# A change to a kernel

A Trainium2 kernel in raw Bass. Each change is traced through the code before it is run; then its result is given, and at the end why.

## The inputs

From the reference program:

~~~python
D_MODEL = 2048
BATCH = 1
SEQ = 256
DEPTH = 1
DEC_BATCH = 8
DEC_SEQ = 16
PAST_LEN = 128
CHUNK = 64
HEAD_DIM = 128
FOX_HEADS = 8
FOX_WIDTH = FOX_HEADS * HEAD_DIM
GDN_HEADS = 8
GDN_DK = 128
GDN_DV = 128
GDN_QK_WIDTH = GDN_HEADS * GDN_DK
GDN_V_WIDTH = GDN_HEADS * GDN_DV
GDN_CONV_CH = 2 * GDN_QK_WIDTH + GDN_V_WIDTH
CONV_W = 4
MIX_WIDTH = FOX_WIDTH + GDN_V_WIDTH
IN_SPLITS = (FOX_WIDTH, FOX_WIDTH, FOX_WIDTH, FOX_HEADS,
             GDN_QK_WIDTH, GDN_QK_WIDTH, GDN_V_WIDTH, GDN_HEADS, GDN_HEADS, GDN_V_WIDTH)
IN_COLS = sum(IN_SPLITS)
QBLK = 128
D_FF = ((8 * D_MODEL + 3 * 256 - 1) // (3 * 256)) * 256
DEEPNORM_ALPHA = (2 * DEPTH) ** 0.25
DEEPNORM_BETA = (8 * DEPTH) ** -0.25
FGATE_BIAS_MEAN = 2.0
DT_MIN = 0.001
DT_MAX = 0.1
LN_EPS = 1e-5
RMS_EPS = 1e-6
L2_EPS = 1e-6
kernel_name = 'hybrid_fox_gdn_streaming_encoder_step'
~~~

The reference program's inputs, by name, type and shape:

~~~text
x_prompt: float32 [1, 256, 2048]
x_sample: float32 [8, 16, 2048]
cache_fox_k: float32 [1, 8, 128, 8, 128]
cache_fox_v: float32 [1, 8, 128, 8, 128]
cache_fox_logf: float32 [1, 8, 128, 8]
state_gdn: float32 [1, 8, 8, 128, 128]
state_gdn_conv: float32 [1, 8, 3, 3072]
ln_in_g: float32 [2048]
ln_in_b: float32 [2048]
w_in: float32 [1, 2048, 7192]
fox_f_bias: float32 [1, 8]
fox_norm_w: float32 [1, 128]
gdn_conv_w: float32 [1, 4, 3072]
gdn_a_log: float32 [1, 8]
gdn_dt_bias: float32 [1, 8]
gdn_norm_w: float32 [1, 128]
w_out: float32 [1, 2048, 2048]
ln_mix_g: float32 [1, 2048]
ln_mix_b: float32 [1, 2048]
ffn_w_gate: float32 [1, 2048, 5632]
ffn_w_up: float32 [1, 2048, 5632]
ffn_w_down: float32 [1, 5632, 2048]
ln_ffn_g: float32 [1, 2048]
ln_ffn_b: float32 [1, 2048]
~~~

## The kernel

This version passes the check below. Parts that the changes do not touch are left out, as marked.

~~~python
from contextlib import ExitStack
import numpy as np
import concourse.bass as bass
from concourse import mybir
F32 = mybir.dt.float32
F32R = mybir.dt.float32r
I32 = mybir.dt.int32
ALU = mybir.AluOpType
ACT = mybir.ActivationFunctionType
AX = mybir.AxisListType.X
P = 128
D = 2048
TT = 3
TOK = TT * P
HEADS = 8
HD = 128
NB = 8
NQ = 16
DFF = 5632
KD = D // P
CW = 512
# ... lines 22 to 27 left out
TAP = 4
# ... lines 29 to 47 left out
G_END = G_DN1 + NCB * NP_DN[1]
C_ID, C_ONE, C_LP, C_LS, C_UP, C_US = (P * n for n in range(6))
C_MP = 6 * P
# ... lines 51 to 56 stand in the diff
STORE_AT = 12
HIDDEN_AT = (4, 7, 10)
GDN_LEVEL = 23
C_BM = C_LV + LEVELS * P
NC = C_BM + NB
def constants():
    i = np.arange(P)
    row, col = i[:, None], i[None, :]
    same = row // NQ == col // NQ
# ... lines 66 to 71 left out
    c[:, C_US:C_US + P] = (row > col) & same
    c[:, C_MP + P:C_MP + 2 * P] = np.where(col <= row, 0, NEG)
# ... lines 74 to 80 stand in the diff
    def __init__(self, program):
        self.program, self.at = program, next(program)
# ... lines 83 to 85 left out
def encoder_layer(nc, x_prompt, x_sample, cache_k, cache_v, cache_logf, state_gdn, state_conv, ln_in_g, ln_in_b,
# ... lines 87 to 92 left out
    def sem(name):
        if name not in sems:
# ... lines 95 to 101 stand in the diff
    def gate_event(step):
        return sem(next(name for name, steps in GATE_STEPS.items() if step in steps))
    def gate_count(step):
        return next(steps.index(step) + 1 for steps in GATE_STEPS.values() if step in steps)
# ... lines 106 to 108 left out
    def sb(ctx, name, shape, dt=F32):
        return ctx.enter_context(nc.sbuf_tensor(name, shape, dt))
    with top:
# ... lines 112 to 118 left out
        cn = sb(top, "cn", [P, NC])
        bank = [top.enter_context(nc.psum_tensor(f"bank{n}", [P, 512], F32)) for n in range(8)]
        halves = raw[:].rearrange("p a c -> p (a c)")
        gb_last = (halves[:, 0:D], halves[:, D:2 * D])
        ident, ones = cn[:, C_ID:C_ID + P], cn[:, C_ONE:C_ONE + P]
# ... lines 124 to 138 left out
        def plain_parts(w, row, c0, slot, dmas=1):
            part = CW // dmas
# ... lines 141 to 253 left out
        def x_evac_act(act, r, norm):
            act.wait_ge(sem("x_ps"), ROUNDS * norm + r + 1)
            dst, src = x_evac(r, aT_hi)
            nc.scalar.activation(dst, src, ACT.Copy).then_inc(sem("x_high"), 1)
        def x_evac_dve(dve, r, norm):
            dve.wait_ge(sem("x_high"), ROUNDS * norm + r + 1)
            lo, src = x_evac(r, aT_lo)
            nc.vector.tensor_tensor(lo, src, x_evac(r, aT_hi)[0], ALU.subtract).then_inc(sem("x_low"), 1)
# ... lines 262 to 278 left out
        mid = ExitStack()
        with mid:
# ... lines 281 to 283 left out
            work_b = sb(mid, "work_b", [P, 2 * NB * HD])
            gb = (work_a[:, 0:D], work_b[:, 0:D])
# ... lines 286 to 292 stand in the diff
            eL = sb(mid, "eL", [P, 2 + NB, HEADS])
            beta = sb(mid, "beta", [P, TT, HEADS])
# ... lines 295 to 300 stand in the diff
            with ExitStack() as ctx:
                wg = sb(ctx, "wg", [P, KD, 24])
# ... lines 303 to 316 left out
                cwraw = sb(ctx, "cwraw", [TAP * 24, P])
# ... lines 318 to 320 left out
                def gates_pe(pe):
# ... lines 322 to 327 left out
                    last.then_inc(gate_event("st_ps"), 1)
                    pe.wait_ge(gate_event("wg_low"), gate_count("wg_low"))
# ... lines 330 to 334 left out
                    last.then_inc(gate_event("g_ps"), 1)
                    yield 20
                    pe.wait_ge(gate_event("gT"), gate_count("gT"))
                    for t in range(TT):
                        last = nc.tensor.transpose(bank[4][:, t * 24:t * 24 + 24], gT[:, t * P:(t + 1) * P],
                                                   ident[0:24, 0:24])
# ... lines 341 to 346 stand in the diff
                        for j, (l, r) in enumerate(pairs):
                            ins = nc.tensor.matmul(sums_ps[:, col:col + r.free_size()], l, r,
# ... lines 349 to 356 left out
                    for t in range(2):
                        sums(S_TP + 8 * t, [(ones, gl[:, t, :])])
# ... lines 359 to 370 stand in the diff
                    nc.scalar.activation(wg_hi[:], wg[:], ACT.Copy).then_inc(gate_event("wg_high"), 1)
                    nc.scalar.activation(ea[:], alog[:], ACT.Exp).then_inc(gate_event("ea"), 1)
                    yield 17
                    act.wait_ge(gate_event("g_ps"), gate_count("g_ps"))
                    nc.scalar.activation(gT[:], bank[3][0:24, 0:TOK], ACT.Copy).then_inc(gate_event("gT"), 1)
                    yield 20
                    act.wait_ge(gate_event("mag"), gate_count("mag"))
                    nc.scalar.activation(mag[:], mag[:], ACT.Exp, scale=-1.0).then_inc(gate_event("emag"), 1)
                    act.wait_ge(gate_event("emag"), gate_count("emag"))
                    nc.scalar.activation(mag[:], mag[:], ACT.Ln, bias=1.0).then_inc(gate_event("lnmag"), 1)
                    nc.scalar.activation(beta[:], gate[:, :, 16:24], ACT.Tanh, scale=0.5).then_inc(gate_event("tanhb"), 1)
                    yield 30
                    act.wait_ge(gate_event("sums"), gate_count("sums"))
                    nc.scalar.activation(eG[:], sums_ps[:, S_G:S_G + 24].rearrange("p (t h) -> p t h", t=TT), ACT.Exp)
                    nc.scalar.activation(eR[:], sums_ps[:, S_R:S_R + 24].rearrange("p (t h) -> p t h", t=TT), ACT.Exp)
                    nc.scalar.activation(eL[:], sums_ps[:, S_TP:S_CC].rearrange("p (t h) -> p t h", h=HEADS), ACT.Exp)\
                        .then_inc(gate_event("exps"), 1)
                def gates_dve(dve):
                    yield 0
                    dve.wait_ge(gate_event("wg_high"), gate_count("wg_high"))
                    nc.vector.tensor_tensor(wg_lo[:], wg[:], wg_hi[:], ALU.subtract).then_inc(gate_event("wg_low"), 1)
                    dve.wait_ge(gate_event("st_ps"), gate_count("st_ps"))
                    for j in range(2):
# ... lines 394 to 399 stand in the diff
                    link(dve, nc.vector.tensor_tensor(
                        gate[:], bank[4][:, 0:72].rearrange("p (t c) -> p t c", t=TT), bias, ALU.add))
                    link(dve, nc.vector.tensor_scalar(gate[:, :, 0:8], gate[:, :, 0:8], -1.0, None, ALU.mult))
                    nc.vector.scalar_tensor_tensor(out=mag[:], in0=gate[:, :, 0:16], scalar=-1.0,
                                                   in1=gate[:, :, 0:16], op0=ALU.mult, op1=ALU.max)\
                        .then_inc(gate_event("mag"), 1)
                    yield 24
                    dve.wait_ge(gate_event("lnmag"), gate_count("lnmag"))
                    link(dve, nc.vector.scalar_tensor_tensor(out=soft[:], in0=gate[:, :, 0:16], scalar=0.0,
                                                             in1=mag[:], op0=ALU.max, op1=ALU.add))
                    nc.vector.tensor_scalar(lf[:], soft[:, :, 0:8], -1.0, None, ALU.mult).then_inc(gate_event("lf_ready"), 1)
                    dve.wait_ge(gate_event("ea"), gate_count("ea"))
# ... lines 412 to 414 left out
                    nc.vector.tensor_tensor(
                        glb[:], gl[:, 2, :].unsqueeze(1).broadcast_to([P, NB, HEADS]),
                        cn[:, C_BM:C_BM + NB].unsqueeze(2).broadcast_to([P, NB, HEADS]), ALU.mult)\
                        .then_inc(gate_event("gl_ready"), 1)
                    dve.wait_ge(gate_event("tanhb"), gate_count("tanhb"))
# ... lines 420 to 423 left out
                    dve.wait_ge(gate_event("exps"), gate_count("exps"))
# ... lines 425 to 431 left out
                    nc.vector.tensor_copy(ccache[:], sums_ps[:, S_CC:S_CC + 64].rearrange("p (b h) -> p b h", b=NB))
                    link(dve, nc.vector.tensor_reduce(tsum[:], tsel[:].rearrange("p b h -> p h b"), AX, ALU.add))
# ... lines 434 to 441 stand in the diff
                    load_gb(sp, gb, ln_in_g, ln_in_b)
                    sp.dma_start(x_res[:, 1, :], x_prompt[0, P:2 * P, :]).then_inc(sem("x_in1"), 16)
# ... lines 444 to 450 left out
                def start_pool(pool):
                    pool.dma_start(cn[:], const_in).then_inc(sem("consts"), 16)
# ... lines 453 to 472 left out
                    pool_wait(pool, gate_event("lf_ready"), gate_count("lf_ready"))
# ... lines 474 to 506 left out
                def start_pe(pe):
# ... lines 508 to 510 left out
                    gemm(pe, G_FOX, NP_IN, aT_hi, aT_lo, 0, 3 * HD, ACC, "acc", 0, first=True,
                         between=Course(gates_pe(pe)))
# ... lines 513 to 518 stand in the diff
                fbuf = sb(ctx, "fbuf", [P, TT, 3 * HD])
                kc, vc = (work_b[:, n * NB * HD:(n + 1) * NB * HD].rearrange("p (b c) -> p b c", b=NB) for n in (0, 1))
# ... lines 521 to 532 left out
                fo = sb(ctx, "fo", [P, TT, HD])
                fsq = sb(ctx, "fsq", [P, TT, HD])
# ... lines 535 to 546 stand in the diff
                    yield 2
                    pe.wait_ge(sem("f_buf"), TT * (h + 1))
# ... lines 549 to 588 left out
                    nc.tensor.transpose(b7[:, 0:P], sc[:, 2, 0:P], ident).then_inc(sem("f_pT_ps1"), 1)
# ... lines 590 to 601 left out
                    last.then_inc(sem("f_o_ps"), 1)
# ... lines 603 to 610 left out
                    def W(name):
                        act.wait_ge(sem(name), h + 1)
# ... lines 613 to 637 left out
                def fox_dve(dve, h):
                    def W(name):
                        dve.wait_ge(sem(name), h + 1)
                    own = [0]
                    def after(ins):
                        own[0] += 1
                        ins.then_inc(sem("f_own"), 1)
                        dve.wait_ge(sem("f_own"), F_OWN * h + own[0])
# ... lines 646 to 722 left out
                def fox_pool(pool):
# ... lines 724 to 726 left out
                    def store(h, last):
# ... lines 728 to 734 left out
                        if not last:
                            pool_wait(pool, sem("f_kcT_ps1"), h + 1)
                            load_cache(kc, cache_k, h + 1, "kc_in")
                            pool_wait(pool, sem("f_o_ps"), h + 1)
# ... lines 739 to 765 left out
            with ExitStack() as ctx:
                early = sb(ctx, "early", [P, 3 * SEG * (NQ + 3)])
                ext = early[:].rearrange("p (a s q) -> p a s q", a=3, s=SEG)
                A, B, T = (early[:, n * TOK:(n + 1) * TOK].rearrange("p (t c) -> p t c", t=TT) for n in range(3))
                cv = work_a[:, 0:3 * TOK].rearrange("p (a c) -> p a c", a=3)
                R, vn, oq = (cv[:, n, :].rearrange("p (t c) -> p t c", t=TT) for n in range(3))
                nq = work_a[:, 3 * TOK:].rearrange("p (a t c) -> p a t c", a=3, t=TT)
                ke = sb(ctx, "ke", [P, TT, HD])
                gT2 = sb(ctx, "g_kqT", [P, 2, TOK])
                dec = sb(ctx, "dec", [P, TT, P])
                go = dec
                U = sb(ctx, "U", [P, TT, P])
# ... lines 778 to 786 stand in the diff
                nrs = sb(ctx, "nrs", [P, 2, TT])
                npol = sb(ctx, "npol", [P, 2, TT])
                grs = sb(ctx, "grs", [P, TT])
                zg = gbuf[:, :, 0:HD]
                kTn, qTn = gT2[:, 0, :], gT2[:, 1, :]
                cvb = (b3, b4, b5)
                lv = [cn[:, C_LV + n * P:C_LV + (n + 1) * P] for n in range(LEVELS)]
                def n_tiles(level):
                    return TT if (1 << level) < NQ else 2
                def tl(x, t, c=P):
                    return x[:, t * c:(t + 1) * c]
                def gdn_pe(pe, h):
                    def W(name):
                        pe.wait_ge(sem(name), h + 1)
                    def L(name, n, per_head):
                        pe.wait_ge(sem(name), per_head * h + n)
                    yield 2
                    pe.wait_ge(sem("g_buf"), TT * (h + 1))
# ... lines 805 to 817 stand in the diff
                    yield 19
                    W("g_nq")
# ... lines 820 to 822 left out
                    W("g_nk")
                    for t in range(TT):
# ... lines 825 to 833 stand in the diff
                    for t in range(TT):
                        last = nc.tensor.matmul(tl(b7, t), tl(qTn, t), tl(kTn, t), start=True, stop=True)
# ... lines 836 to 908 stand in the diff
                        last = nc.tensor.transpose(tl(b6, t), go[:, t, :], ident)
                    last.then_inc(sem("g_oT_ps"), 1)
                def gdn_act(act, h):
                    def W(name):
                        act.wait_ge(sem(name), h + 1)
                    def L(name, n, per_head):
                        act.wait_ge(sem(name), per_head * h + n)
                    yield 2
                    for a in range(3):
                        yield 2 + a
                        L("g_raw_ps", a + 1, 3)
                        nc.scalar.activation(ext[:, a, :, 3:], cvb[a][:, 0:TOK].rearrange("p (s q) -> p s q", q=NQ),
                                             ACT.Copy).then_inc(sem("g_ext"), 1)
                        nc.scalar.activation(cv[:, a, :], cvb[a][:, 0:TOK], ACT.Copy,
                                             scale=cw[:, bass.ds((TAP - 1) * 24 + a * 8 + h, 1)])\
# ... lines 924 to 936 left out
                    for t in range(TT):
                        last = nc.scalar.activation(nq[:, 0, t, :], tl(b6, t), ACT.Copy, scale=nrs[:, 0, t:t + 1])
# ... lines 939 to 963 stand in the diff
                    W("g_S1_ps")
                    nc.scalar.activation(S1[:], b4[:, 0:P], ACT.Copy).then_inc(sem("g_S1"), 1)
                    yield 48
                    W("g_oT_ps")
                    nc.scalar.activation(mixT_hi[:, bass.ds(h + HEADS, 1), :], b6[:, 0:TOK].unsqueeze(1), ACT.Copy,
                                         scale=nwg2[:]).then_inc(sem("g_mix_hi"), 1)
                def gdn_dve(dve, h):
                    V = nc.vector
                    def W(name):
                        dve.wait_ge(sem(name), h + 1)
                    def L(name, n, per_head):
                        dve.wait_ge(sem(name), per_head * h + n)
                    own = [0]
                    def after(ins):
                        own[0] += 1
                        ins.then_inc(sem("g_own"), 1)
                        L("g_own", own[0], G_OWN)
# ... lines 981 to 988 stand in the diff
                        out = cv[:, a, :].rearrange("p (s q) -> p s q", q=NQ)
                        for r in range(TAP - 1):
                            w = cw[:, bass.ds(r * 24 + a * 8 + h, 1)]
                            ins = V.scalar_tensor_tensor(out=out, in0=ext[:, a, :, r:r + NQ], scalar=w, in1=out,
# ... lines 993 to 995 left out
                            else:
                                ins.then_inc(sem("g_sum"), 1)
# ... lines 998 to 1003 left out
                    for a, f in ((0, 1.0 * HD), (1, 1.0)):
                        ins = V.tensor_scalar(nss[:, a, :], nss[:, a, :], f, 4e-6 * f, ALU.mult, ALU.add)
# ... lines 1006 to 1008 left out
                    for t in range(TT):
                        ins = V.tensor_scalar(nq[:, 1, t, :], tl(b7, t), nrs[:, 1, t:t + 1], None, ALU.mult)
                    ins.then_inc(sem("g_nk"), 1)
                    yield 17
                    L("g_tok_ps", 3, 3)
                    for t in range(TT):
                        ins = V.tensor_scalar(nq[:, 2, t, :], tl(b3, t), col(bhalf, t), None, ALU.mult)
# ... lines 1016 to 1022 stand in the diff
                        m = C_MP if t < 2 else C_MS
                        ins = V.scalar_tensor_tensor(out=dec[:, t, :], in0=tl(b3, t), scalar=col(Gc, t),
                                                     in1=cn[:, m + P:m + 2 * P], op0=ALU.add, op1=ALU.add)
                    ins.then_inc(sem("g_decin"), 1)
                    W("g_dec"), W("g_kk_ps")
                    for t in range(TT):
                        ins = V.scalar_tensor_tensor(out=A[:, t, :], in0=tl(b6, t), scalar=col(beta, t),
                                                     in1=dec[:, t, :], op0=ALU.mult, op1=ALU.mult)
                    after(ins)
                    after(V.tensor_tensor(B, A, lv[0].unsqueeze(1).broadcast_to([P, TT, P]), ALU.mult))
                    V.tensor_tensor(T, ident.unsqueeze(1).broadcast_to([P, TT, P]), B, ALU.subtract)\
# ... lines 1034 to 1063 stand in the diff
                                           op0=ALU.mult, op1=ALU.add)
                    V.tensor_scalar(oq[:, 1, :], b5[:, P:2 * P], col(eG, 1), None, ALU.mult).then_inc(sem("g_R1"), 1)
                    yield 41
                    W("g_v1_ps")
# ... lines 1068 to 1075 stand in the diff
                    after(ins)
                    after(V.tensor_scalar(gss[:], gss[:], 1.0 / HD, 1e-6, ALU.mult, ALU.add))
                    rsqrt(grs[:], gss[:], pol[:], after)
                    W("g_zg")
                    for t in range(TT):
                        ins = V.scalar_tensor_tensor(out=go[:, t, :], in0=go[:, t, :], scalar=grs[:, t:t + 1],
                                                     in1=zg[:, t, :], op0=ALU.mult, op1=ALU.mult)
                    ins.then_inc(sem("g_o"), 1)
                    W("g_S2_ps"), W("g_S1")
# ... lines 1085 to 1093 stand in the diff
                                           scalar=nwg2[:], in1=mixT_hi[:, bass.ds(h + HEADS, 1), :], op0=ALU.mult,
                                           op1=ALU.subtract).then_inc(sem("g_mix"), 1)
# ... lines 1096 to 1101 left out
                def gdn_pool(pool, h):
                    G = nc.gpsimd
                    def W(name):
                        pool_wait(pool, sem(name), h + 1)
# ... lines 1106 to 1118 left out
                    for b in range(NB):
                        pool.dma_start(
                            o_cs[0, b].rearrange("r (a g c) -> r a g c", a=3, c=HD)[:, :, bass.ds(h, 1), :]
                            .rearrange("r a o c -> r a (o c)"),
                            gbuf[(b + 1) * NQ - 3:(b + 1) * NQ, 2, 0:3 * HD].rearrange("p (a c) -> p a c", a=3))\
# ... lines 1124 to 1139 stand in the diff
                def store_state(eng, h):
                    eng.wait_ge(sem("g_state"), h + 2)
# ... lines 1142 to 1151 left out
                def gdn_sp(sp):
# ... lines 1153 to 1171 left out
                    sp.wait_ge(sem("g_mix"), HEADS + 1)
                    load_gb(sp, gb, ln_mix_g[0], ln_mix_b[0])
                    sp.wait_ge(sem("g_rows_out"), 16 * (NB + 1) * HEADS)
# ... lines 1175 to 1196 left out
                def out_evac(dve, blk, c, t, scale):
                    wait_acc(dve, "acc", blk, t, G_OUT_FOX + NP_HALF * (blk - 2 * HEADS + 1))
                    xs = x_res[:, t, bass.ds(c * CW, CW)]
                    nc.vector.scalar_tensor_tensor(out=xs, in0=xs, scalar=scale, in1=bank[t][:, :], op0=ALU.mult,
                                                   op1=ALU.add).then_inc(sem("acc_free"), 1)
# ... lines 1202 to 1207 stand in the diff
                    for n in range(NCB * NP_HALF):
                        c, m = divmod(n, NP_HALF)
# ... lines 1210 to 1221 left out
                def gdn_stage_pe(pe):
# ... lines 1223 to 1229 left out
                    pe.wait_ge(sem("g_mix"), HEADS + 1)
# ... lines 1231 to 1254 left out
        with ExitStack() as ctx:
# ... lines 1256 to 1273 left out
            def hidden_pe(pe, j, last=False):
                for t in range(TT):
# ... lines 1276 to 1278 left out
                    for k in range(4):
                        ins = nc.tensor.transpose(bank[6 + t % 2][:, k * P:(k + 1) * P],
# ... lines 1281 to 1498 left out
~~~

## The check

Each version is built for the chip and then run in the instruction-level simulator with its race detector on. The run must end, and the outputs must be finite and agree with the reference within bounds. A version can fail by a data race, a semaphore race, a deadlock, NaN or inf, wrong values, a read of memory that it has not written, or a refusal by the build. The simulator fills memory that was never written with NaN and refuses most reads of bytes that still belong to an earlier tile.

## Change 1, to the kernel above

~~~diff
--- before.py
+++ after.py
@@ -51,6 +51,7 @@
 C_MS = C_MP + 2 * P
 C_LV = C_MS + 2 * P
 LEVELS = 7
+SAMPLE_LEVELS = 4
 F_OWN = 14
 G_OWN = 32
 GDN_TOK = (11, 14, 17)
@@ -74,7 +75,8 @@
     c[:, C_MS + P:C_MS + 2 * P] = np.where((col <= row) & same, 0, NEG)
     for n in range(LEVELS):
         s = 1 << n
-        c[:, C_LV + n * P:C_LV + (n + 1) * P] = (row // (2 * s) == col // (2 * s)) & (row // s % 2 == 1) & (col // s % 2 == 0)
+        below = (row // (2 * s) == col // (2 * s)) & (row // s % 2 == 1) & (col // s % 2 == 0)
+        c[:, C_LV + n * P:C_LV + (n + 1) * P] = below if n == 0 else below.T
     c[:, C_BM:C_BM + NB] = row // NQ == np.arange(NB)[None, :]
     return c
 class Course:
@@ -95,7 +97,7 @@
             sems[name] = top.enter_context(nc.semaphore(name))
         return sems[name]
     GATE_STEPS = {
-        "gates_pe": ("st_ps", "g_ps", "gate_ps", "sums", "cT_ps"),
+        "gates_pe": ("st_ps", "g_ps", "gate_ps", "sums"),
         "gates_act": ("wg_high", "ea", "gT", "emag", "lnmag", "tanhb", "exps"),
         "gates_dve": ("wg_low", "mag", "lf_ready", "gl_ready", "c_ready"),
     }
@@ -286,7 +288,6 @@
             gate = sb(mid, "gate", [P, TT, 24])
             cfox = sb(mid, "cfox", [P, TT, HEADS])
             ccache = sb(mid, "ccache", [P, NB, HEADS])
-            nGT = sb(mid, "nGT", [HEADS, TOK])
             Gc = sb(mid, "Gc", [P, TT, HEADS])
             eG = sb(mid, "eG", [P, TT, HEADS])
             eR = sb(mid, "eR", [P, TT, HEADS])
@@ -295,6 +296,7 @@
             bhalf = sb(mid, "bhalf", [P, TT, HEADS])
             nbe = sb(mid, "nbe", [P, TT, HEADS])
             cprev = sb(mid, "cprev", [P, 24, NB * 3])
+            parity = sb(mid, "parity", [P, 2])
             nwg = sb(mid, "nwg", [P, 1])
             nwg2 = sb(mid, "nwg2", [P, 1])
             gbuf = sb(mid, "gbuf", [P, TT, CW])
@@ -341,6 +343,7 @@
                     last.then_inc(gate_event("gate_ps"), 1)
                     yield 30
                     pe.wait_ge(gate_event("gl_ready"), gate_count("gl_ready"))
+                    nc.tensor.transpose(bank[4][:, 128:128 + TAP * 24], cwraw[:], ident[0:TAP * 24, 0:TAP * 24])
                     LP, LS = cn[:, C_LP:C_LP + P], cn[:, C_LS:C_LS + P]
                     UP, US = cn[:, C_UP:C_UP + P], cn[:, C_US:C_US + P]
                     def sums(col, pairs):
@@ -359,12 +362,6 @@
                     sums(S_TS, [(ones, glb[:].rearrange("p b h -> p (b h)"))])
                     sums(S_CC, [(LP, lc[:].rearrange("p b h -> p (b h)"))])
                     sums(S_CT, [(ones, lc[:].rearrange("p b h -> p (b h)"))]).then_inc(gate_event("sums"), 1)
-                    nc.tensor.transpose(bank[4][:, 128:128 + TAP * 24], cwraw[:], ident[0:TAP * 24, 0:TAP * 24])
-                    yield 38
-                    pe.wait_ge(gate_event("c_ready"), gate_count("c_ready"))
-                    for t in range(TT):
-                        last = nc.tensor.transpose(bank[7][0:HEADS, t * P:(t + 1) * P], Gc[:, t, :], ident)
-                    last.then_inc(gate_event("cT_ps"), 1)
                 def gates_act(act):
                     yield 0
                     act.wait_ge(sem("small"), 16 * 11)
@@ -394,6 +391,8 @@
                         nc.vector.tensor_copy(
                             cprev[:].rearrange("p (g c) r -> p c g r", g=2)[:, 6 * j:6 * j + 6],
                             bank[6 + j][:, 0:288].rearrange("p (c g r) -> p c g r", c=6, g=2))
+                    nc.vector.tensor_reduce(parity[:], cn[:, C_BM:C_BM + NB].rearrange("p (j a) -> p a j", a=2), AX,
+                                            ALU.add)
                     yield 20
                     dve.wait_ge(gate_event("gate_ps"), gate_count("gate_ps"))
                     bias = gbias[:].unsqueeze(1).broadcast_to([P, TT, 24])
@@ -434,8 +433,6 @@
                     nc.vector.tensor_tensor(cfox[:, 2, :], sums_ps[:, S_C + 16:S_C + 24], tsum[:], ALU.add)\
                         .then_inc(gate_event("c_ready"), 1)
                     yield 38
-                    dve.wait_ge(gate_event("cT_ps"), gate_count("cT_ps"))
-                    nc.vector.tensor_scalar(nGT[:], bank[7][0:HEADS, 0:TOK], -1.0, None, ALU.mult)
                     nc.vector.tensor_copy(cw[:], bank[4][:, 128:128 + TAP * 24])
                 def start_sp(sp):
                     sp.dma_start(x_res[:, 0, :], x_prompt[0, 0:P, :]).then_inc(sem("x_in0"), 16)
@@ -513,6 +510,12 @@
             b3, b4, b5, b6, b7 = bank[3:8]
             def tiles(ap, n=TT):
                 return ap.rearrange("p (t c) -> p t c", t=n)
+            def by_parity(x):
+                return x.rearrange("p (a x) -> p a x", a=2)[:, :, 0:P].rearrange("p a (j x) -> p a j x", j=4)[:, :, :, 0:NQ]
+            def of_parity(ps):
+                return ps.rearrange("p (j a i) -> p a j i", j=4, a=2)
+            def pairs():
+                return [(a, j, slice(32 * j, 32 * j + 32)) for a in range(2) for j in range(4)]
             def per_token(x, h, n=TT):
                 return x[:, 0:n, bass.ds(h, 1)].broadcast_to([P, n, HD])
             with ExitStack() as ctx:
@@ -535,12 +538,6 @@
                 fss = sb(ctx, "fss", [P, TT])
                 frs = sb(ctx, "frs", [P, TT])
                 qT, kT = qkT[:, 0, :], qkT[:, 1, :]
-                def by_parity(x):
-                    return x.rearrange("p (a x) -> p a x", a=2)[:, :, 0:P].rearrange("p a (j x) -> p a j x", j=4)[:, :, :, 0:NQ]
-                def of_parity(ps):
-                    return ps.rearrange("p (j a i) -> p a j i", j=4, a=2)
-                def pairs():
-                    return [(a, j, slice(32 * j, 32 * j + 32)) for a in range(2) for j in range(4)]
                 def fox_pe(pe, h):
                     def W(name):
                         pe.wait_ge(sem(name), h + 1)
@@ -778,9 +775,10 @@
                 qkd = sb(ctx, "qkd", [P, TT, P])
                 Z = qkd
                 qkdT = sb(ctx, "qkdT", [P, TT, P])
-                S, vm = (work_b[:, n * NB * HD:(n + 1) * NB * HD].rearrange("p (b c) -> p b c", b=NB) for n in (0, 1))
-                flat = work_b[:, NB * HD:]
-                ngh, ksT = flat[0:HEADS, 0:TOK], flat[:, 512:768].rearrange("p (a c) -> p a c", a=2)
+                S = work_b[:, 0:NB * HD].rearrange("p (b c) -> p b c", b=NB)
+                vm = work_b[:, NB * HD:NB * HD + 2 * HD].rearrange("p (a c) -> p a c", a=2)
+                kqm = work_b[:, NB * HD + 2 * HD:NB * HD + 2 * HD + 4 * (P + NQ)].rearrange("p (n c) -> p n c", n=2)
+                gcol = sb(ctx, "gcol", [P, TT])
                 S1 = sb(ctx, "S1", [P, HD])
                 gss = sb(ctx, "gss", [P, TT])
                 nss = sb(ctx, "nss", [P, 2, TT])
@@ -805,13 +803,15 @@
                     for a in range(3):
                         yield 2 + a
                         if a == 0:
-                            W("g_state"), W("g_mix")
+                            W("g_state")
                         for t in range(TT):
                             last = nc.tensor.transpose(tl(cvb[a], t), gbuf[:, t, a * HD:(a + 1) * HD], ident)
                         last.then_inc(sem("g_raw_ps"), 1)
                     for a, bk in enumerate((b6, b7, b3)):
                         yield GDN_TOK[a]
                         L("g_cv", a + 1, 3)
+                        if a == 0:
+                            W("g_mix")
                         for t in range(TT):
                             last = nc.tensor.transpose(tl(bk, t), tl(cv[:, a, :], t), ident)
                         last.then_inc(sem("g_tok_ps"), 1)
@@ -825,9 +825,10 @@
                         last = nc.tensor.transpose(tl(b5, t), nq[:, 1, t, :], ident)
                     last.then_inc(sem("g_kT_ps"), 1)
                     yield 21
-                    W("g_qT"), W("g_kT"), W("g_ngh"), W("g_nv")
-                    nc.tensor.matmul(b3[:, 0:TOK], ones[0:HEADS, :], ngh, start=True, stop=True)\
-                        .then_inc(sem("g_dec_ps"), 1)
+                    W("g_qT"), W("g_kT"), W("g_gcol"), W("g_nv")
+                    for t in range(TT):
+                        last = nc.tensor.transpose(tl(b3, t), gcol[:, t:t + 1].broadcast_to([P, P]), ident)
+                    last.then_inc(sem("g_dec_ps"), 1)
                     for t in range(TT):
                         last = nc.tensor.matmul(tl(b6, t), tl(kTn, t), tl(kTn, t), start=True, stop=True)
                     last.then_inc(sem("g_kk_ps"), 1)
@@ -836,73 +837,89 @@
                     last.then_inc(sem("g_qk_ps"), 1)
                     yield 22
                     pe.wait_ge(sem("g_S_in"), 16 * (h + 1))
-                    for b in range(NB):
-                        last = nc.tensor.matmul(b4[:, 0:2 * P].rearrange("p (a c) -> p a c", a=2)[:, :, b * NQ:(b + 1) * NQ],
-                                                S[:, b, :], gT2[:, :, 2 * P + b * NQ:2 * P + (b + 1) * NQ],
-                                                start=True, stop=True)
-                    last.then_inc(sem("g_ksT_ps"), 1)
+                    for n in range(2):
+                        for a, j, c in pairs():
+                            last = nc.tensor.matmul(b4[c, n * P:(n + 1) * P], kqm[:, n, a * P + 32 * j:a * P + 32 * j + 32],
+                                                    S[:, 2 * j + a, :], start=(a == 0), stop=(a == 1))
+                    last.then_inc(sem("g_ks_ps"), 1)
                     yield 24
                     W("g_T1")
-                    for t in range(TT):
-                        last = nc.tensor.transpose(tl(b5, t), T[:, t, :], ident)
-                    last.then_inc(sem("g_U1_ps"), 1)
+                    nc.tensor.transpose(tl(b5, 0), T[:, 0, :], ident).then_inc(sem("g_U1a_ps"), 1)
+                    for t in (1, 2):
+                        last = nc.tensor.transpose(tl(b6, t), T[:, t, :], ident)
+                    last.then_inc(sem("g_U1b_ps"), 1)
                     W("g_qkd")
                     for t in range(TT):
                         last = nc.tensor.transpose(tl(b3, t), qkd[:, t, :], ident)
                     last.then_inc(sem("g_qkdT_ps"), 1)
-                    W("g_ksT")
-                    for a in range(2):
-                        last = nc.tensor.transpose(b7[:, a * P:(a + 1) * P], ksT[:, a, :], ident)
-                    last.then_inc(sem("g_ks_ps"), 1)
                     for n in range(1, LEVELS):
                         yield GDN_LEVEL + 2 * n
-                        L("g_U", n, LEVELS), L("g_B", n, LEVELS - 1)
-                        for t in range(n_tiles(n)):
-                            last = nc.tensor.matmul(tl(b6, t), B[:, t, :], U[:, t, :], start=True, stop=True)
-                        last.then_inc(sem("g_Z_ps"), 1)
+                        L("g_Ua", n, LEVELS)
+                        if n == 1:
+                            W("g_oq2")
+                        nc.tensor.matmul(tl(b4, 0), A[:, 0, :], U[:, 0, :], start=True, stop=True)\
+                            .then_inc(sem("g_Za_ps"), 1)
                         if n > 1:
-                            for t in range(n_tiles(n)):
-                                last = nc.tensor.transpose(tl(b4, t), U[:, t, :], ident)
-                            last.then_inc(sem("g_T_ps"), 1)
+                            nc.tensor.transpose(tl(b5, 1), U[:, 0, :], ident).then_inc(sem("g_Ta_ps"), 1)
+                        L("g_Ub", n, LEVELS)
+                        for t in range(1, n_tiles(n)):
+                            last = nc.tensor.matmul(tl(b6, t), A[:, t, :], U[:, t, :], start=True, stop=True)
+                        last.then_inc(sem("g_Zb_ps"), 1)
+                        if n > 1:
+                            for t in range(1, n_tiles(n)):
+                                last = nc.tensor.transpose(b7[:, (t - 1) * P:t * P], U[:, t, :], ident)
+                            last.then_inc(sem("g_Tb_ps"), 1)
+                        if n == SAMPLE_LEVELS:
+                            W("g_R2"), W("g_qkdT")
+                            nc.tensor.matmul(tl(b3, 0), U[:, 2, :], R[:, 2, :], start=True, stop=True)\
+                                .then_inc(sem("g_v2_ps"), 1)
                         yield GDN_LEVEL + 2 * n + 1
-                        L("g_Z", n, LEVELS - 1)
+                        L("g_Za", n, LEVELS - 1)
                         if n > 1:
-                            L("g_Tl", n - 1, LEVELS - 2)
-                        for t in range(n_tiles(n)):
-                            last = nc.tensor.matmul(tl(b5, t), T[:, t, :], Z[:, t, :], start=True, stop=True)
-                        last.then_inc(sem("g_UZ_ps"), 1)
+                            L("g_Ta", n - 1, LEVELS - 2)
+                        nc.tensor.matmul(tl(b5, 0), T[:, 0, :], Z[:, 0, :], start=True, stop=True)\
+                            .then_inc(sem("g_UZa_ps"), 1)
+                        L("g_Zb", n, LEVELS - 1)
+                        if n > 1:
+                            L("g_Tb", n - 1, LEVELS - 2)
+                        for t in range(1, n_tiles(n)):
+                            last = nc.tensor.matmul(tl(b7, t + 1), T[:, t, :], Z[:, t, :], start=True, stop=True)
+                        last.then_inc(sem("g_UZb_ps"), 1)
+                        if n == SAMPLE_LEVELS + 1:
+                            W("g_v2")
+                            nc.tensor.matmul(tl(b3, 2), qkdT[:, 2, :], vn[:, 2, :], start=True, stop=True)
                     yield 38
-                    L("g_U", LEVELS, LEVELS), W("g_R2"), W("g_qkdT")
-                    nc.tensor.matmul(tl(b6, 0), U[:, 0, :], nq[:, 2, 0, :], start=True, stop=True)
-                    nc.tensor.matmul(tl(b6, 2), U[:, 2, :], R[:, 2, :], start=True, stop=True)\
-                        .then_inc(sem("g_v02_ps"), 1)
+                    L("g_Ua", LEVELS, LEVELS)
+                    nc.tensor.matmul(tl(b6, 0), U[:, 0, :], nq[:, 2, 0, :], start=True, stop=True)\
+                        .then_inc(sem("g_v0_ps"), 1)
                     yield 39
-                    W("g_v02"), W("g_ke")
+                    W("g_v0"), W("g_ke")
                     nc.tensor.matmul(tl(b4, 0), ke[:, 0, :], vn[:, 0, :], start=True, stop=True)\
                         .then_inc(sem("g_S1_ps"), 1)
-                    nc.tensor.matmul(tl(b7, 0), qkdT[:, 0, :], vn[:, 0, :], start=True, stop=True)
-                    nc.tensor.matmul(tl(b7, 2), qkdT[:, 2, :], vn[:, 2, :], start=True, stop=True)
+                    nc.tensor.matmul(tl(b3, 0), qkdT[:, 0, :], vn[:, 0, :], start=True, stop=True)
                     yield 40
                     W("g_S1")
                     nc.tensor.matmul(b5[:, 0:P], tl(kTn, 1), S1[:], start=True, stop=True)
                     nc.tensor.matmul(b5[:, P:2 * P], tl(qTn, 1), S1[:], start=True, stop=True)\
                         .then_inc(sem("g_ks1_ps"), 1)
                     yield 41
-                    W("g_R1")
+                    L("g_Ub", LEVELS, LEVELS), W("g_R1")
                     nc.tensor.matmul(tl(b6, 0), U[:, 1, :], R[:, 1, :], start=True, stop=True)\
                         .then_inc(sem("g_v1_ps"), 1)
                     yield 42
+                    def streams(j):
+                        rows = slice(32 * j, 32 * j + 32)
+                        return nc.tensor.matmul((b7, b5)[j % 2][:, j // 2 * 2 * P:(j // 2 + 1) * 2 * P], ke[rows, 2, :],
+                                                vm[rows].rearrange("p a c -> p (a c)"), start=True, stop=True)
                     W("g_vm")
-                    nc.tensor.matmul(b3[:, :], ke[:, 2, :], vm[:, 0:4, :].rearrange("p b c -> p (b c)"), start=True,
-                                     stop=True)
+                    streams(0), streams(1).then_inc(sem("g_S01_ps"), 1)
                     W("g_v1")
-                    nc.tensor.matmul(tl(b7, 1), qkdT[:, 1, :], vn[:, 1, :], start=True, stop=True)\
+                    nc.tensor.matmul(tl(b3, 1), qkdT[:, 1, :], vn[:, 1, :], start=True, stop=True)\
                         .then_inc(sem("g_o_ps"), 1)
                     nc.tensor.matmul(b4[:, 0:P], ke[:, 1, :], vn[:, 1, :], start=True, stop=True)\
                         .then_inc(sem("g_S2_ps"), 1)
-                    W("g_R1")
-                    nc.tensor.matmul(b5[:, :], ke[:, 2, :], vm[:, 4:8, :].rearrange("p b c -> p (b c)"), start=True,
-                                     stop=True).then_inc(sem("g_Ss_ps"), 1)
+                    W("g_S01_ps")
+                    streams(2), streams(3).then_inc(sem("g_Ss_ps"), 1)
                     yield 47
                     W("g_o")
                     for t in range(TT):
@@ -939,25 +956,35 @@
                     last.then_inc(sem("g_nq"), 1)
                     yield 19
                     W("g_qT_ps")
-                    nc.scalar.activation(qTn, b4[:, 0:TOK], ACT.Copy).then_inc(sem("g_qT"), 1)
+                    nc.scalar.activation(qTn, b4[:, 0:TOK], ACT.Copy)
+                    act.wait_ge(sem("g_zero"), 1)
+                    nc.scalar.activation(by_parity(kqm[:, 1, :]), of_parity(tl(b4, 2)), ACT.Copy).then_inc(sem("g_qT"), 1)
                     yield 21
                     W("g_decin")
                     nc.scalar.activation(dec[:], dec[:], ACT.Exp).then_inc(sem("g_dec"), 1)
-                    yield 22
-                    W("g_ksT_ps")
-                    nc.scalar.activation(ksT, b4[:, 0:2 * P].rearrange("p (a c) -> p a c", a=2), ACT.Copy)\
-                        .then_inc(sem("g_ksT"), 1)
                     yield 24
-                    W("g_U1_ps")
-                    nc.scalar.activation(U[:], tiles(b5[:, 0:TOK]), ACT.Copy).then_inc(sem("g_U"), 1)
+                    W("g_U1a_ps")
+                    nc.scalar.activation(U[:, 0, :], tl(b5, 0), ACT.Copy).then_inc(sem("g_Ua"), 1)
+                    W("g_U1b_ps")
+                    nc.scalar.activation(U[:, 1:3, :], tiles(b6[:, P:TOK], 2), ACT.Copy).then_inc(sem("g_Ub"), 1)
                     W("g_qkdT_ps")
                     nc.scalar.activation(qkdT[:], tiles(b3[:, 0:TOK]), ACT.Copy).then_inc(sem("g_qkdT"), 1)
                     for n in range(2, LEVELS):
                         yield GDN_LEVEL + 2 * n
                         m = n_tiles(n)
-                        L("g_T_ps", n - 1, LEVELS - 2)
-                        nc.scalar.activation(T[:, 0:m, :], tiles(b4[:, 0:m * P], m), ACT.Copy)\
-                            .then_inc(sem("g_Tl"), 1)
+                        L("g_Ta_ps", n - 1, LEVELS - 2)
+                        nc.scalar.activation(T[:, 0, :], tl(b5, 1), ACT.Copy).then_inc(sem("g_Ta"), 1)
+                        L("g_Tb_ps", n - 1, LEVELS - 2)
+                        nc.scalar.activation(T[:, 1:m, :], tiles(b7[:, 0:(m - 1) * P], m - 1), ACT.Copy)\
+                            .then_inc(sem("g_Tb"), 1)
+                        if n == 2:
+                            W("g_ks_ps")
+                        for b in range(2 * n - 4, min(2 * n - 2, NB)):
+                            yield GDN_LEVEL + 2 * n + b % 2
+                            last = nc.scalar.activation(S[:, b, :], S[:, b, :], ACT.Copy,
+                                                        scale=eL[:, 2 + b, bass.ds(h, 1)])
+                            if b == NB - 1:
+                                last.then_inc(sem("g_Sdec"), 1)
                     act.wait_ge(sem("g_rows_out"), 16 * (NB + 1) * (h + 1))
                     nc.scalar.activation(zg, gbuf[:, :, 3 * HD:], ACT.Tanh, scale=0.5).then_inc(sem("g_thz"), 1)
                     yield 39
@@ -981,8 +1008,8 @@
                     def col(x, t):
                         return x[:, t, bass.ds(h, 1)]
                     yield 0
-                    V.tensor_scalar(ngh, nGT[:], cn[0:HEADS, bass.ds(C_ID + h, 1)], None, ALU.mult)\
-                        .then_inc(sem("g_ngh"), 1)
+                    V.tensor_scalar(gcol[:].unsqueeze(2), Gc[:, :, bass.ds(h, 1)], -1.0, None, ALU.mult)\
+                        .then_inc(sem("g_gcol"), 1)
                     for a in range(3):
                         yield 2 + 3 * a
                         L("g_ext", a + 1, 3), L("g_pre", a + 1, 3), L("g_tap", a + 1, 3)
@@ -1016,7 +1043,8 @@
                     ins.then_inc(sem("g_nv"), 1)
                     yield 19
                     W("g_kT_ps")
-                    V.tensor_copy(kTn, b5[:, 0:TOK]).then_inc(sem("g_kT"), 1)
+                    V.tensor_copy(kTn, b5[:, 0:TOK])
+                    V.tensor_copy(by_parity(kqm[:, 0, :]), of_parity(tl(b5, 2))).then_inc(sem("g_kT"), 1)
                     yield 21
                     W("g_dec_ps")
                     for t in range(TT):
@@ -1034,30 +1062,32 @@
                         .then_inc(sem("g_T1"), 1)
                     W("g_qk_ps")
                     V.tensor_tensor(qkd[:], tiles(b7[:, 0:TOK]), dec[:], ALU.mult).then_inc(sem("g_qkd"), 1)
-                    W("g_T1")
-                    V.tensor_tensor(B, A, lv[1].unsqueeze(1).broadcast_to([P, TT, P]), ALU.mult)\
-                        .then_inc(sem("g_B"), 1)
                     yield 24
                     W("g_ks_ps")
-                    V.scalar_tensor_tensor(out=R[:, 2, :], in0=b7[:, 0:P], scalar=col(nbe, 2), in1=nq[:, 2, 2, :],
+                    V.scalar_tensor_tensor(out=R[:, 2, :], in0=tl(b4, 0), scalar=col(nbe, 2), in1=nq[:, 2, 2, :],
                                            op0=ALU.mult, op1=ALU.add).then_inc(sem("g_R2"), 1)
-                    V.tensor_scalar(oq[:, 2, :], b7[:, P:2 * P], col(eG, 2), None, ALU.mult).then_inc(sem("g_oq2"), 1)
+                    V.tensor_scalar(oq[:, 2, :], tl(b4, 1), col(eG, 2), None, ALU.mult).then_inc(sem("g_oq2"), 1)
                     for n in range(1, LEVELS):
                         yield GDN_LEVEL + 2 * n
                         m = n_tiles(n)
-                        L("g_Z_ps", n, LEVELS - 1)
-                        V.tensor_copy(Z[:, 0:m, :], tiles(b6[:, 0:m * P], m)).then_inc(sem("g_Z"), 1)
-                        if n + 1 < LEVELS:
-                            V.tensor_tensor(B, A, lv[n + 1].unsqueeze(1).broadcast_to([P, TT, P]), ALU.mult)\
-                                .then_inc(sem("g_B"), 1)
+                        L("g_Za_ps", n, LEVELS - 1)
+                        V.tensor_tensor(Z[:, 0, :], tl(b4, 0), lv[n], ALU.mult).then_inc(sem("g_Za"), 1)
+                        L("g_Zb_ps", n, LEVELS - 1)
+                        V.tensor_tensor(Z[:, 1:m, :], tiles(b6[:, P:m * P], m - 1),
+                                        lv[n].unsqueeze(1).broadcast_to([P, m - 1, P]), ALU.mult)\
+                            .then_inc(sem("g_Zb"), 1)
+                        if n == SAMPLE_LEVELS:
+                            W("g_v2_ps")
+                            V.tensor_copy(vn[:, 2, :], tl(b3, 0)).then_inc(sem("g_v2"), 1)
                         yield GDN_LEVEL + 2 * n + 1
-                        L("g_UZ_ps", n, LEVELS - 1), L("g_U", n, LEVELS)
-                        V.tensor_tensor(U[:, 0:m, :], U[:, 0:m, :], tiles(b5[:, 0:m * P], m), ALU.subtract)\
-                            .then_inc(sem("g_U"), 1)
+                        L("g_UZa_ps", n, LEVELS - 1), L("g_Ua", n, LEVELS)
+                        V.tensor_tensor(U[:, 0, :], U[:, 0, :], tl(b5, 0), ALU.subtract).then_inc(sem("g_Ua"), 1)
+                        L("g_UZb_ps", n, LEVELS - 1), L("g_Ub", n, LEVELS)
+                        V.tensor_tensor(U[:, 1:m, :], U[:, 1:m, :], tiles(b7[:, 2 * P:(m + 1) * P], m - 1), ALU.subtract)\
+                            .then_inc(sem("g_Ub"), 1)
                     yield 38
-                    W("g_v02_ps")
-                    V.tensor_copy(vn[:, 0, :], tl(b6, 0))
-                    V.tensor_copy(vn[:, 2, :], tl(b6, 2)).then_inc(sem("g_v02"), 1)
+                    W("g_v0_ps")
+                    V.tensor_copy(vn[:, 0, :], tl(b6, 0)).then_inc(sem("g_v0"), 1)
                     yield 40
                     W("g_ks1_ps")
                     V.scalar_tensor_tensor(out=R[:, 1, :], in0=b5[:, 0:P], scalar=col(nbe, 1), in1=nq[:, 2, 1, :],
@@ -1068,8 +1098,8 @@
                     V.tensor_copy(vn[:, 1, :], tl(b6, 0)).then_inc(sem("g_v1"), 1)
                     yield 42
                     W("g_o_ps"), W("g_oq2")
-                    V.tensor_copy(go[:, 0, :], tl(b7, 0))
-                    after(V.tensor_tensor(go[:, 1:3, :], oq[:, 1:3, :], tiles(b7[:, P:3 * P], 2), ALU.add))
+                    V.tensor_copy(go[:, 0, :], tl(b3, 0))
+                    after(V.tensor_tensor(go[:, 1:3, :], oq[:, 1:3, :], tiles(b3[:, P:3 * P], 2), ALU.add))
                     for t in range(TT):
                         ins = V.scalar_tensor_tensor(out=R[:, t, :], in0=go[:, t, :], scalar=1.0, in1=go[:, t, :],
                                                      op0=ALU.mult, op1=ALU.mult, accum_out=gss[:, t:t + 1])
@@ -1085,9 +1115,10 @@
                     V.scalar_tensor_tensor(out=S1[:], in0=S1[:], scalar=eL[:, 1, bass.ds(h, 1)], in1=b4[:, 0:P],
                                            op0=ALU.mult, op1=ALU.add)
                     W("g_Ss_ps"), W("g_Sdec")
-                    V.tensor_tensor(S[:, 0:4, :], S[:, 0:4, :], tiles(b3[:, :], 4), ALU.add)
-                    V.tensor_tensor(S[:, 4:8, :], S[:, 4:8, :], tiles(b5[:, :], 4), ALU.add)\
-                        .then_inc(sem("g_state"), 1)
+                    for v, bk in enumerate((b7, b5)):
+                        part = S.rearrange("p (u v w) c -> p u v (w c)", u=2, v=2)[:, :, v, :]
+                        ins = V.tensor_tensor(part, part, tiles(bk[:, :], 2), ALU.add)
+                    ins.then_inc(sem("g_state"), 1)
                     yield 48
                     W("g_mix_hi")
                     V.scalar_tensor_tensor(out=mixT_lo[:, bass.ds(h + HEADS, 1), :], in0=b6[:, 0:TOK].unsqueeze(1),
@@ -1124,16 +1155,14 @@
                             .then_inc(sem("g_rows_out"), 16)
                     W("g_nk")
                     G.tensor_tensor(ke[:], nq[:, 1], per_token(eR, h), ALU.mult).then_inc(sem("g_ke"), 1)
-                    W("g_ksT_ps")
-                    G.tensor_tensor(S[:], S[:], per_token(eL[:, 2:, :], h, NB), ALU.mult).then_inc(sem("g_Sdec"), 1)
+                    W("g_v2")
+                    G.tensor_tensor(vm, vn[:, 2, :].unsqueeze(1).broadcast_to([P, 2, HD]),
+                                    parity[:].unsqueeze(2).broadcast_to([P, 2, HD]), ALU.mult)\
+                        .then_inc(sem("g_vm"), 1)
                     W("g_thz")
                     G.tensor_scalar(zg, zg, 1.0, None, ALU.add).then_inc(sem("g_zg1"), 1)
                     W("g_zg1")
                     G.tensor_tensor(zg, zg, gbuf[:, :, 3 * HD:], ALU.mult).then_inc(sem("g_zg"), 1)
-                    W("g_v02")
-                    G.tensor_tensor(vm[:], vn[:, 2, :].unsqueeze(1).broadcast_to([P, NB, HD]),
-                                    cn[:, C_BM:C_BM + NB].unsqueeze(2).broadcast_to([P, NB, HD]), ALU.mult)\
-                        .then_inc(sem("g_vm"), 1)
                 def load_state(eng, h):
                     eng.dma_start(S[:], state_gdn[0, :, bass.ds(h, 1)].rearrange("b o k v -> k b (o v)"))\
                         .then_inc(sem("g_S_in"), 16)
@@ -1202,6 +1231,8 @@
                 def gdn_stage_dve(dve):
                     dve.sem_inc(sem("g_state"), 1)
                     dve.sem_inc(sem("g_mix"), 1)
+                    dve.wait_ge(sem("f_o_ps"), HEADS)
+                    nc.vector.memset(kqm, 0.0).then_inc(sem("g_zero"), 1)
                     with dve.Fori(0, HEADS - 1) as i:
                         dve_block(dve, G_GDN + NP_IN, i, NP_IN, Course(gdn_dve(dve, i)))
                     mixer = Course(gdn_dve(dve, HEADS - 1))
~~~

### Trace

1. The hunks, in order.
- `SAMPLE_LEVELS = 4`; `lv[n]` is transposed for n ≥ 1.
- `cT_ps`, `nGT` and the `Gc` transposes go. The `cwraw` transpose moves ahead of `sums`. `parity` is new.
- `kqm` and a two-plane `vm` sit in `work_b`; `gcol` replaces `ngh`. `by_parity` and `pairs` move out.
- `gdn_pe`: `g_mix` wait moved; `gcol` transposes into b3; masked matmuls into b4; level loop split into a/b halves over b4 to b7; `streams` into b7 and b5; outputs in b3.
- `gdn_act`: `kqm[:, 1]` copy, split U and T copies, decay of `S`.
- `gdn_dve`: `kqm[:, 0]` copy, masked Z, `g_v2`, state update.
- `gdn_pool`: `vm` from `parity`. `gdn_stage_dve`: memset of `kqm`, `g_zero`.

2. Gates. Is the `cw` copy still ordered without `cT_ps`? The transpose precedes the matmul that carries `sums`, ScalarE waits on `sums`, and VectorE waits on `exps` before the copy. Earlier bank 4 reads precede `gl_ready`, which the transpose waits on. `parity` reads `cn`; the TensorE wait on `consts` is left out, but `st_ps` is waited on first. `gcol` reads `Gc` on VectorE after the gate stage.

3. `kqm`. It spans `work_b` columns 1280 to 1855 (4 × 144 = 576, two planes of 288), inside 2048 and clear of `vm` at 1024 to 1279. These bytes were `vc`; the memset waits for `f_o_ps` ≥ 8. `by_parity` writes a·144 + 32j + 0..15. The matmul reads a·128 + 32j + 0..31. For a = 0 the data lies in the first 16 columns, and for a = 1 at 144 + 32j, the second 16. The rest stays zero, which is correct masking. ScalarE waits on `g_zero`. VectorE's copy waits on `g_kT_ps`, and TensorE issues that after `W("g_nq")` and `W("g_nk")`. The link from the memset's completion is VectorE's own later increments; completion order is not printed as a wait on `g_zero`. This is a weak suspicion.

4. The `g_ks_ps` group. Per n, four matmuls with `start=True` go to quadrants 0 to 3, then four accumulate. n = 1 starts only after n = 0 ends, so clearing bits leaves finished data intact. `S` is loaded (`g_S_in`); b4 was freed by `g_qT` at yield 21; `kqm` is covered by `g_qT` and `g_kT`.

5. Bank b6 at yield 24. The `U1b` transposes follow `W("g_T1")`, which follows the `A` reads of b6 closed by `after`. At n = 1, `Zb` waits for `g_Ub` ≥ 1, the ScalarE evacuation. At n = 2 it waits for `g_Ub` ≥ 2, which follows `UZb_ps`, which followed `g_Zb` ≥ 1.

6. Bank b5. TensorE writes tile 1 (`Ta`) after `g_Ua` ≥ n, so VectorE's read of tile 0 has finished. `UZa` waits for `g_Ta` ≥ n − 1, the ScalarE read. At n = 1 it follows `g_Ua` ≥ 1. Both engines stay apart.

7. Bank b7. `Tb` at n = 2 writes columns 0 to 255 after `g_Ub` ≥ 2; `UZb` writes 256 to 511 after `g_Tb`. For m = 3 VectorE reads `b7[:, 256:512]`, for m = 2 `256:384`, matching `tl(b7, t + 1)`. The `qkd` read of b7 ends before `W("g_qkd")`.

8. Bank b4 in the loop. `Za` at n = 1 waits on `g_oq2`; the `R2` read precedes it on VectorE but carries `g_R2`, which TensorE waits on only at n = 4. The passing code also had unwaited earlier reads covered by a later increment (`g_v02` on the second copy), and the Trainium skill, PSUM page, calls the VectorE queue strict FIFO; the same form closes here on `g_oq2`. `Za` at n waits `g_Ua` ≥ n, downstream of `g_Za` ≥ n − 1.

9. `Z = qkd`. Does VectorE write `Z[:, 0]` while the `qkdT` transposes read `qkd`? It waits on `g_Za_ps`, from a matmul issued after those transposes. Matmuls complete in program order, as the Trainium skill, TensorE page, states.

10. `A` aliases `early`, read now by TensorE until n = 6; the next head's `ext` writes wait on `g_raw_ps`, issued later on TensorE. `vn` and `R` alias `cv`. `vn[:, 2]` at n = 4 overwrites k of `cv`, long since transposed. b3: the `v2` matmul waits `g_qkdT`; the n = 5 write waits `g_v2`. `U[:, 2]` is final at `g_Ub` ≥ 4, waited at n = 4.

11. Decay of `S`. n = 2..5 give b = 0,1 / 2,3 / 4,5 / 6,7; n = 6 gives range(8, 8). `W("g_ks_ps")` protects the matmul reads, and the DMA load is ordered through it. Yield values stay ascending: 27, 27, 28, 29.

12. The tail. `streams(0)` writes b7 columns 0 to 255 after `g_Ub` ≥ 7, from row tile 0. `streams(1)` writes b5 columns 0 to 255 from row tile 1, after `g_R1`, which ends the b5 reads. `streams(2)` and `(3)` use other row tiles in the same banks, and `W("g_S01_ps")` separates them. Does `streams(1)` clash with the full-array `ks1` matmuls in b5? They completed before `g_R1`. After `streams(2)` and `(3)`, the next head's b5 and b7 writes follow `g_state`. `streams(0)` completion is covered by the increment on `streams(1)`. Layout: j = 2u + v holds batches 4u + 2v + w, matching `part`.

13. The moved `g_mix` wait. The `mixT_lo` read is of b6; the first b6 write of the next head is `a == 0` of the token transposes, now guarded. The raw transposes write b3 to b5 after `g_state`, which follows the `go` reads of b3 and the `S1` read of b4. What else did `g_mix` order? `g_oT_ps` is on TensorE itself. `yield 38` writes b6 after `g_Ua` ≥ 7, which VectorE raises after its last `Zb` read in queue order.

14. Counts. Per head: `g_Ua`, `g_Ub` 1 + 6 = 7; `g_Za`, `g_Zb` 6; `g_Ta`, `g_Tb` 5. Two engines increment `g_Ua`, but VectorE waits for value n first. No `after` was added or removed, so `G_OWN` holds. Pool order: `g_v2` arrives at n = 4, before `g_thz`, so no cycle forms. `vm` rewriting for head h + 1 follows `g_v2`, downstream of the earlier streams.

15. Values. `Za` = Aᵀ U masked by the transposed `lv[n]`, against the old (A∘lv)ᵀ U. With U block diagonal at size s, the mask commutes, so they agree. The `gcol` transpose gives −G[col] on each row, as the old ones-matmul did.

16. Legality. The transpose input has free step 0; `streams(3)` starts at partition 96, one of the listed positions 0/32/64/96. On a step-0 transpose operand the Trainium skill does not say.

17. Weighing. No certain fault was found. The riskiest accesses are the same-bank row-tile writes, closed by `W("g_S01_ps")`, and VectorE's `kqm[:, 0]` copy after the memset without a `g_zero` wait. A race report or a build refusal is possible; a pass is the more likely result.

Verdict before the run: it passes the check (chance of passing: 62 in 100).

### Result

The version passed the check.

## Why change 1 passed

A near version failed with a data race:

~~~text
PsumBankConflict: PSUM bank conflict (core 0): PE WRITE(bank7) and the earlier PE WRITE(bank7) both use PSUM bank 7, partitions 0-31, and nothing orders them: the earlier instruction is PE instruction #2050 and engine PE is only synchronized with PE instructions through #2046. PSUM collision: two Tensor Engine matmuls from different row tiles (stationary operands at SBUF partitions 0 and 64, tiling mode 32x128) write the same PSUM bank quadrant (partitions 0-127 and 0-127) without ordering. The PE array runs different row tiles of one tiling mode concurrently; on trn2 this is NRT error 1004 (PSUM_COLLISION) at 4 or more fp32 columns per matmul and silently wrong sums at 1-2 columns.
[cut]
~~~

From that version to this one:

~~~diff
--- before.py
+++ after.py
@@ -913,5 +913,5 @@
                                                 vm[rows].rearrange("p a c -> p (a c)"), start=True, stop=True)
                     W("g_vm")
-                    streams(0), streams(1)
+                    streams(0), streams(1).then_inc(sem("g_S01_ps"), 1)
                     W("g_v1")
                     nc.tensor.matmul(tl(b3, 1), qkdT[:, 1, :], vn[:, 1, :], start=True, stop=True)\
@@ -919,4 +919,5 @@
                     nc.tensor.matmul(b4[:, 0:P], ke[:, 1, :], vn[:, 1, :], start=True, stop=True)\
                         .then_inc(sem("g_S2_ps"), 1)
+                    W("g_S01_ps")
                     streams(2), streams(3).then_inc(sem("g_Ss_ps"), 1)
                     yield 47
~~~

The easiest place to break is `streams(j)`. Each call takes `ke[rows, 2, :]` from partitions 32j to 32j + 31 and writes all 128 partitions of `(b7, b5)[j % 2]`. So `streams(0)` and `streams(2)` both write b7, columns 0 to 255 and 256 to 511, from row tiles 0 and 64; `streams(1)` and `streams(3)` share b5 from row tiles 32 and 96.

The rule comes from the Trainium skill, PSUM page, and the message repeats it: different row tiles may not write one bank × quadrant at once, and software must synchronize them. Program order on TensorE is not enough, since row tiles run concurrently.

The near version had no increment on `streams(1)` and no wait for it before `streams(2)`; the `W("g_v1")` there answers a matmul issued before the streams. Its message names bank 7 and stationary operands at partitions 0 and 64, which are `streams(0)` and `streams(2)`. The full-array matmuls into b3 and b4 issued between them did not order the pair in the simulator.

`streams(1).then_inc(sem("g_S01_ps"), 1)` with `W("g_S01_ps")` closes it. One increment covers `streams(0)` too, because the Trainium skill, TensorE page, states that matmuls end in program order. The b5 pair likely had the same fault; the message shown does not name it. At 256 columns per matmul an overlap on the chip would raise error 1004 (not run).

The trace in hindsight. The forecast was right. Step 12 decided it: it found the row tiles sharing b7 and b5 and closed them with `W("g_S01_ps")`.

Step 2 rested on left-out lines for `consts` and `cwraw`; step 3 used `W("g_nk")`, printed, but left the memset order open. Step 8 leaned on FIFO order to cover the `R2` read through `g_oq2`. The run settles these for the simulator only: no race was reported on `kqm[:, 0]` or b4, and the build accepted the step-0 `gcol` transpose and `streams(3)` at partition 96. Their behaviour on the chip is not run.

To carry over. When a change splits a matmul into 32-row slices of the stationary operand, list the PSUM bank × quadrant that each slice writes. Two different row tiles of one tiling mode in one bank × quadrant need a wait or an explicit drain between them, even on disjoint columns and in TensorE program order.
